# A change to a kernel

A Trainium2 kernel in Tile. Each change is traced through the code before it is run; then its result is given, and at the end why.

## The inputs

From the reference program:

~~~python
D_MODEL = 1024
BATCH = 1
SEQ = 256
DEPTH = 2
HEAD_DIM = 64
A_HEADS = 8
A_KV = 2
B_HEADS = 8
B_KV = 2
C_HEADS = 16
D_FF = 2816
GRID_W = 64
Q_BLOCK = 128
WINDOW = 128
NA_KH = 8
NA_KW = 16
ROPE_THETA = 10000.0
EPS = 1e-6
EVEN_IN = (A_HEADS + 2 * A_KV + B_HEADS + 2 * B_KV) * HEAD_DIM
EVEN_OUT = (A_HEADS + B_HEADS) * HEAD_DIM
ODD_IN = 3 * C_HEADS * HEAD_DIM
ODD_OUT = C_HEADS * HEAD_DIM
NEG_INF = -1e30
kernel_name = "hybrid_axial_window_neighbourhood_encoder"
_drawn_inputs = setup_inputs
def setup_inputs(seed: int = 0) -> dict:
    key = jax.random.key(seed)
    ks = iter(jax.random.split(key, 32))
    f32 = jnp.float32
    n_even = (DEPTH + 1) // 2
    n_odd = DEPTH // 2
    def w(shape, fan_in):
        return jax.random.normal(next(ks), shape, f32) * (fan_in ** -0.5)
    def gain(shape):
        return 1.0 + 0.1 * jax.random.normal(next(ks), shape, f32)
    return {
        "x": jax.random.normal(next(ks), (BATCH, SEQ, D_MODEL), f32),
        "ffn1_norm": gain((DEPTH, D_MODEL)),
        "ffn1_w_gate": w((DEPTH, D_MODEL, D_FF), D_MODEL),
        "ffn1_w_up": w((DEPTH, D_MODEL, D_FF), D_MODEL),
        "ffn1_w_down": w((DEPTH, D_FF, D_MODEL), D_FF),
        "mix_norm": gain((DEPTH, D_MODEL)),
        "ffn2_norm": gain((DEPTH, D_MODEL)),
        "ffn2_w_gate": w((DEPTH, D_MODEL, D_FF), D_MODEL),
        "ffn2_w_up": w((DEPTH, D_MODEL, D_FF), D_MODEL),
        "ffn2_w_down": w((DEPTH, D_FF, D_MODEL), D_FF),
        "even_w_in": w((n_even, D_MODEL, EVEN_IN), D_MODEL),
        "a_q_norm": gain((n_even, HEAD_DIM)),
        "a_k_norm": gain((n_even, HEAD_DIM)),
        "b_sink": 0.5 * jax.random.normal(next(ks), (n_even, B_HEADS), f32),
        "even_w_out": w((n_even, EVEN_OUT, D_MODEL), EVEN_OUT),
        "odd_w_qkv": w((n_odd, D_MODEL, ODD_IN), D_MODEL),
        "c_rel_bias": 0.1 * jax.random.normal(next(ks), (n_odd, C_HEADS, 2 * NA_KH - 1, 2 * NA_KW - 1), f32),
        "odd_w_out": w((n_odd, ODD_OUT, D_MODEL), ODD_OUT),
        "final_norm": gain((D_MODEL,)),
    }
def setup_inputs(seed=0):
    import zlib
    import numpy as np
    out = dict(_drawn_inputs(seed))
    spreads = {}
    factors = {'a_q_norm': 7.02, 'a_k_norm': 7.752, 'b_sink': 42.889, 'c_rel_bias': 3.317}
    for name, (base, spread) in spreads.items():
        noise = np.random.default_rng([zlib.crc32(name.encode()), seed]).standard_normal(out[name].shape)
        drawn = base * np.exp(spread * noise) if base else spread * noise
        out[name] = __import__('jax').numpy.asarray(drawn.astype(out[name].dtype))
    for name, factor in factors.items():
        out[name] = (out[name] * factor).astype(out[name].dtype)
    return out
~~~

## The kernel

This version passes the check below. Parts that the changes do not touch are left out, as marked.

~~~python
from contextlib import ExitStack
from functools import partial
import numpy as np
import concourse.bass as bass
import concourse.tile as tile
from concourse import mybir
F32 = mybir.dt.float32
F32R = mybir.dt.float32r
BF16 = mybir.dt.bfloat16
U16 = mybir.dt.uint16
AF = mybir.ActivationFunctionType
ALU = mybir.AluOpType
AX = mybir.AxisListType
PSUM = bass.MemoryType.PSUM
P = 128
T = 256
NT = 2
D = 1024
KD = D // P
FF = 2816
HD = 64
GRID_W = 64
ROWS = T // GRID_W
EPS = 1e-6
THETA = 10000.0
NEG = -1e30
SCALE = HD ** -0.5
FF_CHUNKS = [512, 512, 512, 512, 512]
FF_MIXED = 256
DOWN = {
    0: "p0 p1 p2 s3 p4 s5 p6 s7 p8 p10 p9",
    2: "p0 p2 p1 p3 s5 p4 s7 s8 p10 p6 p9",
    3: "p0 p2 s5 s3 p4 s8 p10 p6 p1 p9 p7",
    5: "p3 p0 s2 s5 p4 s1 p9 s7 s8 p6 p10",
}
SILUS = {0: 3, 2: 3, 3: 3, 5: 3}
FIT = {"wp": 7, "sum": 3}
RAWS = 3
RATE = {0: 0.6, 2: 0.68, 3: 0.51, 5: 0.68}
DOWN_RATE = {0: 1.24, 2: 1.38, 3: 1.32, 5: 1.2}
ENDS = {0: [0.43, 0], 2: [0.4, 1], 3: [0.34, 3], 5: [0.26, 2]}
EVEN_RATE = [0.38, 0.48, 0.48, 0.48, 0.5]
ODD_RATE = [0.51, 0.41, 0.51, 0.49, 0.51, 0.39, 0.49, 0.51]
HELD = 2
X_WAIT = 5
R_WAIT = 3
GLU_WAIT = 6
TURN_WAIT = [1, 16]
SUMS_AHEAD = {0: 3, 2: 3, 3: 3, 5: 4}
QUARTERS = {0: 3, 2: 3, 3: 3, 5: 4}
PLACES = {0: 2, 2: 2, 3: 2, 5: 3}
SUMS_WAIT = [8, 2]
SILU_WAIT = [3, 4, 2]
NAT_WAIT = 2
ROPE_WAIT = [3, 3]
KB_WAIT = {
    "a": [8, 7],
    "b": [8, 9],
}
KA_WAITS = [[1, 6], [0, 5]]
QA_WAIT = [9, 9]
ROWS, ROWS_WAIT = 4, 30
BIAS_WAIT, BIAS_GAP = 4, [0, 3]
EVEN_GAP = {
    "a": [2, 2, 2, 2, 2, 2, 2, 2],
    "b": [2, 2, 2, 3, 2, 2, 3, 2],
}
ODD_GAP = [[7, 4, 4, 4, 4, 4, 4, 4], [3, 3, 5, 3, 3, 3, 5, 4]]
EVEN_WAITS = {
    "a": [[2, 3, 4, 0], [0, 3, 3, 1, 1, 1], [2, 3, 4, 0], [0, 3, 3, 1, 1, 0], [2, 3, 2, 0], [0, 3, 3, 1, 0, 0], [3, 4, 3, 0], [1, 3, 3, 1, 3, 0]],
    "b": [[1, 3, 3, 0], [0, 3, 4, 0, 0, 1], [1, 3, 2, 1], [0, 3, 0, 0, 3, 2], [2, 3, 2, 2], [0, 3, 2, 0, 0, 1], [0, 3, 2, 0], [0, 2, 2, 0, 0, 1]],
}
ODD_WAITS = [
    [[2, 4, 5, 4], [4, 5, 5, 3, 1, 2], [2, 4, 5, 4], [2, 5, 5, 3, 3, 2], [2, 4, 5, 4], [2, 6, 3, 3, 1, 2], [2, 4, 7, 4], [2, 4, 6, 3, 0, 2]],
    [[0, 2, 4, 4], [4, 3, 3, 5, 0, 3], [0, 4, 4, 4], [4, 3, 3, 6, 0, 2], [0, 4, 4, 6], [4, 2, 3, 5, 0, 2], [0, 4, 4, 4], [4, 2, 1, 5, 0, 0]],
]
SEVEN = {
    0: {2: 3},
    2: {1: 2, 3: 2},
    3: {1: 2, 3: 2},
    5: {2: 3},
}
AHEAD_RATE = {
    0: 0.81,
    2: 0.62,
    3: 0.55,
    5: 0.6,
}
SEVEN_RATE = {
    0: 1.0,
    2: 1.09,
    3: 1.2,
    5: 1.08,
}
SEVEN_WAIT = {
    0: 22,
    2: 4,
    3: 5,
    5: 6,
}
SEVEN_GAP = {
    0: 2,
    2: 4,
    3: 2,
    5: 3,
}
WARM = 6
FILL = [1, 2]
SQ_WAIT = [4, 8]
AHEAD_START = 8
FIRST = [1, 1, 2, 2, 2]
FILLER = 96
HALF = [slice(0, HD), slice(HD, P)]
ROW = 224
BANKS = {"pj": 2, "s": 3, "o": 1, "tp": 2}
ORDERED = {
    mybir.EngineType.PE, mybir.EngineType.Activation, mybir.EngineType.DVE, mybir.EngineType.SP, mybir.EngineType.Pool
}
class Split:
    def __init__(self, raw, uses, last=False, narrow=False, kind="wp", then=None):
        self.raw, self.last, self.narrow, self.kind, self.then = raw, last, narrow, kind, then
        n = raw.shape[1]
        self.left = sum(uses[i % len(uses)] for i in range(n))
        self.parts, self.made = None, 0
    def step(self):
        return 1 if self.narrow else self.raw.shape[1]
class Piece:
    def __init__(self, split, i):
        self.split, self.i, self.w = split, i, split.raw.shape[-1]
def constants():
    f = np.float32
    def angles(pos, dim):
        inv = f(THETA) ** (-np.arange(0, dim, 2, dtype=f) / f(dim))
        a = pos.astype(f)[:, None] * inv[None, :]
        return np.cos(a), np.sin(a)
    pos = np.arange(T)
    c1, s1 = angles(pos, HD)
    cr, sr = angles(pos // GRID_W, HD // 2)
    cc, sc = angles(pos % GRID_W, HD // 2)
    ax_c = np.concatenate([cr, cr, cc, cc], 1)
    ax_s = np.concatenate([-sr, sr, -sc, sc], 1)
    ro_c = np.concatenate([c1, c1], 1)
    ro_s = np.concatenate([-s1, s1], 1)
    tab = np.stack([ax_c, ax_s, ro_c, ro_s, ro_c * f(SCALE), ro_s * f(SCALE)], 1)
    tab = tab.reshape(NT, P, 6, HD).transpose(1, 0, 2, 3).reshape(P, NT * 6 * HD)
    ident = np.eye(P, dtype=f)
    q = np.arange(P)[:, None]
    k = np.arange(P)[None, :]
    far0 = np.where(k <= q, f(0), f(NEG))
    far1 = np.where(k >= q, f(0), f(NEG))
    col = np.arange(GRID_W)
    start = np.clip(col - 8, 0, GRID_W - 16)
    inside = (col[None, :] >= start[:, None]) & (col[None, :] < start[:, None] + 16)
    near = np.where(inside, f(0), f(NEG))
    near = np.concatenate([near, near], 0)[:, ::-1]
    mats = np.concatenate([ident, near], 1)
    far = np.concatenate([far0, far1], 1)
    return {
        "c_tab": np.ascontiguousarray(tab.astype(f)),
        "c_mats": np.ascontiguousarray(mats.astype(f)),
        "c_far": np.ascontiguousarray(far.astype(f)),
    }
def pairs(stage):
    return [({"p": "plain", "s": "strassen"}[o[0]], int(o[1:])) for o in DOWN[stage].split()]
class Stage:
    def __init__(self, n):
        self.n, self.hT, self.r = n, [[], []], [None, None]
class Trunk:
    def __init__(self, ctx, tc, a, out):
        self.ctx, self.tc, self.nc, self.a, self.out = ctx, tc, tc.nc, a, out
        pool = lambda name, bufs, **kw: ctx.enter_context(tc.tile_pool(name=name, bufs=bufs, **kw))
        self.one = pool("one", 1)
        self.ph = None
        self.raw = pool("raw", RAWS)
        self.wp = pool("wp", FIT["wp"])
        self.two = pool("two", 2)
        self.acc = pool("acc", 1, space=PSUM)
        self.n = 0
        self.rate = RATE[0]
        self.tasks, self.last, self.last_v = [], [], [[], []]
        self.units, self.whole, self.queue, self.due, self.half = self.plan(), [], [], 0, None
        self.live = {kind: 0 for kind in FIT}
        self.ahead = len(FIRST) - RAWS
        self.hts = {}
    def name(self, s):
        self.n += 1
        return f"{s}_{self.n}"
    def bank(self, tag):
        return self.acc.tile([P, 512], F32, tag=tag, name=self.name(tag), bufs=BANKS[tag])
    def t(self, shape, tag, bufs=1, dtype=F32):
        return self.ph.tile(shape, dtype, tag=tag, name=self.name(tag), bufs=bufs)
    def little(self, shape, tag, bufs=1):
        return self.two.tile(shape, F32, tag=tag, name=self.name(tag), bufs=bufs)
    def phase(self, body, *args):
        with self.tc.tile_pool(name=self.name("phase"), bufs=1, reuse_waits="tile") as self.ph:
            body(*args)
    def spawn(self, gen, wait=0):
        task = [wait, gen]
        self.tasks.append(task)
        return task
    def start(self, gen):
        task = self.spawn(gen)
        self.step(task)
        return task
    def step(self, task):
        try:
            task[0] = next(task[1])
        except StopIteration:
            self.tasks.remove(task)
            task[1] = None
    def finish(self, task):
        while task[1] is not None:
            self.tick(False)
    def tick(self, supply=True):
        self.low()
        for task in list(self.tasks):
            task[0] -= 1
            if task[0] <= 0 and task[1] is not None:
                self.step(task)
        if supply:
            self.due += self.rate
            n = self.whole[0].step() if self.whole else 1
            if self.due >= n and self.room():
                self.due = min(self.due - n, n)
                self.supply()
    def room(self):
        if not self.whole:
            return False
        split = self.whole[0]
        return split.made > 0 or self.live[split.kind] < FIT[split.kind]
    def plan(self):
        a = self.a
        def columns(w2d, spans, units=None, kind="narrow"):
            w = sum(n for _, n in spans)
            k = 0
            for nk in units or (4, 4):
                pieces, o = [], 0
                for c0, n in spans:
                    src = w2d[k * P : (k + nk) * P, c0 : c0 + n].rearrange("(k p) n -> p k n", p=P)
                    pieces.append(((slice(0, P), slice(0, nk), slice(o, o + n)), src))
                    o += n
                yield pieces, nk, w, [2], kind
                k += nk
        def ffn(n, l, stage):
            c0 = 0
            for ci, w in enumerate(FF_CHUNKS):
                first = stage == 0 and c0 == 0
                if ci in SEVEN[stage]:
                    for k in range(0, KD, 2):
                        pieces = []
                        for i, name in enumerate(("_w_gate", "_w_up")):
                            src = a[n + name][l][k * P : (k + 2) * P, c0 : c0 + w].rearrange("(k p) n -> p k n", p=P)
                            pieces.append(((slice(0, P), slice(0, 2), slice(i * w, i * w + w)), src))
                        yield pieces, 2, D, [2], "strassen" if k >= KD - 2 * SEVEN[stage][ci] else "wide"
                    c0 += w
                    continue
# ... lines 257 to 265 left out
            for i, (kind, pair) in enumerate(pairs(stage)):
                src = a[n + "_w_down"][l][2 * pair * P : 2 * (pair + 1) * P, :].rearrange("(k p) n -> p k n", p=P)
                uses = [2, 3 if stage == 5 and i >= len(pairs(stage)) - HELD else 2]
                yield [(slice(0, P), src)], 2, D, uses, "wide" if kind == "plain" else kind
        def even():
            w_in, w_out = a["even_w_in"][0], a["even_w_out"][0]
            for spans in ([(512, 256), (1280, 256)], [(768, 512)], [(0, 512)]):
                yield from columns(w_in, spans)
            for g in (1, 0):
                for nh in range(2):
                    pieces = []
                    for s in range(2):
                        r0 = g * 512 + s * 256
                        src = w_out[r0 : r0 + 256, nh * 512 : nh * 512 + 512].rearrange("(j p) n -> p j n", p=HD)
                        pieces.append((slice(64 * s, 64 * s + 64), src))
                    yield pieces, 4, 512, [2], "narrow"
        def odd():
            w_qkv, w_out = a["odd_w_qkv"][0], a["odd_w_out"][0]
            for g in range(2):
                for i in (1, 0, 2):
                    yield from columns(w_qkv, [(i * D + g * 512, 512)])
            for g in range(2):
                for nh in range(2):
                    src = w_out[g * 512 : g * 512 + 512, nh * 512 : nh * 512 + 512].rearrange("(j p) n -> p j n", p=P)
                    yield [(slice(0, P), src)], 4, 512, [2], "narrow"
# ... lines 291 to 296 left out
    def load(self):
# ... lines 298 to 301 left out
        if nk * w > 512:
            raw = self.raw.tile([P, nk, w], F32, tag="raw", name=self.name("raw"))
# ... lines 304 to 307 left out
        halves = lambda t: t.rearrange("p (a w) -> p a w", a=2)
        if kind == "strassen":
            self.coming(self.strassen(raw, halves))
        else:
            views = [halves(raw[:, k, :]) for k in range(nk)] if w == D else [raw[:, k : min(k + 2, nk), :] for k in range(0, nk, 2)]
            self.coming([Split(view, uses, view is views[-1], kind == "narrow") for view in views])
    def coming(self, splits):
        self.whole += splits
        self.queue += [Piece(split, i) for split in splits for i in range(split.raw.shape[1])]
    def strassen(self, raw, halves):
        add = lambda o, x, y: self.nc.vector.tensor_tensor(o, x, y, op=ALU.add)
        first, second = halves(raw[:, 0, :]), halves(raw[:, 1, :])
        b21, b22, b11, b12 = (t[:, i, :] for t in (first, second) for i in range(2))
        flat = raw.rearrange("p k n -> p (k n)")
        def two_sums():
            two = splits[2].raw = self.t([P, 2, 512], "two")
            add(two, second[:, 1:2, :].to_broadcast([P, 2, 512]), halves(flat[:, 512:1536]))
        def other_sums():
            add(b12, splits[2].raw[:, 1, :], b22)
            add(b11, b12, b21)
# ... lines 328 to 334 left out
    def supply(self):
# ... lines 336 to 340 left out
        if split.parts is None:
            if split.kind == "wp":
                split.parts = [self.wp.tile([P, 2, 512], F32R, tag=n, name=self.name(n)) for n in ("hi", "lo")]
# ... lines 344 to 353 left out
    def low(self):
# ... lines 355 to 360 left out
        if split.then is not None:
            split.then()
            split.then = None
        if split.last and sl.stop == split.raw.shape[1]:
            if self.ahead:
                self.ahead -= 1
            else:
                self.load()
    def take(self, n):
        while len(self.queue) < n:
            self.load()
        got, self.queue = self.queue[:n], self.queue[n:]
        return got
    def mm(self, ps, lh, piece, first, last, sl=slice(None), on=False):
        split = piece.split
        while split.made <= piece.i:
            self.supply()
        if self.half is not None and self.half[0] is split and self.half[1].stop > piece.i:
            self.low()
        (h, l), (wh, wl) = lh, (t[:, piece.i, sl] for t in split.parts)
# ... lines 381 to 387 left out
    def high_part(self, hi, src):
        self.nc.scalar.activation(hi, src, AF.Copy)
    def low_part(self, lo, src, hi):
        self.nc.vector.tensor_tensor(lo, src, hi.bitcast(F32), op=ALU.subtract)
    def rstd(self, ss, n, width):
        nc = self.nc
        v = self.two.tile([P, 8], F32, tag="var", name=self.name("var"))
        nc.vector.tensor_scalar(v[:, :n], ss, 1.0 / width, EPS, op0=ALU.mult, op1=ALU.add)
        r = self.two.tile([P, 8], F32, tag=f"rstd{n}", name=self.name("rstd"), bufs=4)
        nc.gpsimd.tensor_tensor(r[:, :n], v[:, :n], self.mhalf[:, :n], op=ALU.pow)
        return r
    def row_rstd(self, tt, dest):
        nc = self.nc
        ss = self.two.tile([P, 2], F32, tag="ss", name=self.name("ss"))
        for i in range(2):
            sq = self.one.tile([P, 512], F32, tag="sq", name=self.name("sq"))
            nc.scalar.activation(sq, self.x[tt][:, i * 512 : i * 512 + 512], AF.Square, accum_out=ss[:, i : i + 1])
            yield 1
        s = self.two.tile([P, 1], F32, tag="s1", name=self.name("s1"))
        nc.vector.tensor_tensor(s, ss[:, 0:1], ss[:, 1:2], op=ALU.add)
        dest[tt] = self.rstd(s, 1, D)[:, 0:1]
    def part_h(self, tb, tt, i, k, j):
        if (i, tt) not in self.hts:
            self.hts[i, tt] = [self.one.tile([P, KD, P], F32R, tag=f"hT{tt}{p}", name=self.name(f"t{p}")) for p in "hl"]
        hi, lo = (t[:, k, :] for t in self.hts[i, tt])
        gain = self.gains[:, i * KD + k : i * KD + k + 1]
        self.nc.scalar.activation(hi, tb[:, j * P : j * P + P], AF.Copy, scale=gain)
        return hi, lo
    def part_l(self, tb, tt, i, k, j, hl):
        gain = self.gains[:, i * KD + k : i * KD + k + 1]
        self.nc.vector.scalar_tensor_tensor(
            hl[1], tb[:, j * P : j * P + P], gain, hl[0].bitcast(F32), op0=ALU.mult, op1=ALU.subtract
        )
    def prepare(self, tt, i, half, dest):
        nc = self.nc
        tb = self.bank("tp")
        for j in range(4):
            b = half * 4 + j
            nc.tensor.transpose(tb[:, j * P : (j + 1) * P], self.x[tt][:, b * P : (b + 1) * P], self.ident)
        yield 1
        his = [self.part_h(tb, tt, i, half * 4 + j, j) for j in range(4)]
        yield 1
        for j, hl in enumerate(his):
            self.part_l(tb, tt, i, half * 4 + j, j, hl)
        dest += his
    def ready(self, tt):
        while len(self.now.hT[tt]) < KD:
            self.tick(False)
        return self.now.hT[tt]
    def rstd_of(self, tt):
        while self.now.r[tt] is None:
            self.tick(False)
        return self.now.r[tt]
    def turned(self, src, n=4):
        tb = self.bank("tp")
        for i in range(n):
            self.nc.tensor.transpose(tb[:, i * P : (i + 1) * P], src[:, i * P : (i + 1) * P], self.ident)
        return tb
    def turned_over(self, m, w):
        two = self.t([P, 512], "turned", 3)
        planes, back = (t.bitcast(U16)[:, : 2 * w] for t in (two, m))
        self.nc.scalar.copy(planes.rearrange("p (h c) -> p h c", h=2), back.rearrange("p (c h) -> p h c", h=2))
        yield TURN_WAIT[0]
        self.nc.sync.dma_start_transpose(back.rearrange("p (j t) -> p j t", t=P), planes)
        yield TURN_WAIT[1]
        self.nc.scalar.copy(planes.rearrange("p (c h) -> p h c", h=2), back.rearrange("p (h c) -> p h c", h=2))
        yield 1
        return two
    def split_psum(self, tb, n, tag, dest):
        hi = self.t([P, n, P], f"{tag}h", 1, F32R)
        lo = self.t([P, n, P], f"{tag}l", 1, F32R)
        flat = lambda t: t.rearrange("p a b -> p (a b)")
        self.high_part(flat(hi), tb[:, : n * P])
        yield 1
        self.low_part(flat(lo), tb[:, : n * P], flat(hi))
        dest += [(hi[:, i, :], lo[:, i, :]) for i in range(n)]
    def stack_q(self, tb, tag, bufs, dest):
        X = [self.t([P, 4 * P], f"{tag}{s}", bufs, F32R) for s in range(2)]
        for s in range(2):
            self.high_part(X[s][HALF[s]], tb[HALF[s]])
        yield 1
        for s in range(2):
            self.low_part(X[s][HALF[1 - s]], tb[HALF[s]], X[s][HALF[s]])
        dest += [[X[s][:, b * P : b * P + P] for s in range(2)] for b in range(4)]
    def stack_k(self, tb, Z, X):
        for s in range(2):
            self.high_part(Z[s][HALF[s]], tb[HALF[s]])
        yield 1
        for s in range(2):
            self.nc.gpsimd.tensor_copy(X[s][HALF[1 - s]], Z[s][HALF[s]].bitcast(F32))
            self.low_part(X[s][HALF[s]], tb[HALF[s]], Z[s][HALF[s]])
    def keys_tiles(self, shape, name, bufs=1):
        Z, X = ([self.t(shape, f"{name}{kind}{s}", bufs, F32R) for s in range(2)] for kind in "zx")
        for s in range(2):
            self.nc.gpsimd.memset(Z[s][HALF[1 - s]].bitcast(F32), 0.0)
        return Z, X
    def project(self, hT, pieces, tag):
        ps = self.bank(tag)
        n = len(pieces)
        for k in range(n):
            self.mm(ps[:, : pieces[k].w], hT[k], pieces[k], k == 0, k == n - 1)
        return ps
    def add_to_x(self, tt, sl, ps, scale, last=True):
        nxt = self.next
        if nxt.n < 6:
            yield 1
        x = self.x[tt][:, sl.start : sl.start + ps.shape[-1]]
        self.nc.vector.scalar_tensor_tensor(x, ps, scale, x, op0=ALU.mult, op1=ALU.add)
        if last:
            self.after(tt, sl, nxt)
    def first_gates(self, W):
        nc, now = self.nc, self.now
        ps = [self.bank("s") for _ in range(NT)]
        turned = []
        def turn(j):
            banks = [self.bank("pj" if j % 2 else "tp") for _ in range(NT)]
            for tt in range(NT):
                if j + tt == 1 and j == 0:
                    self.warm(FILL[0])
                for i in range(2):
                    k = 2 * j + i
                    nc.tensor.transpose(banks[tt][:, i * P : i * P + P], self.x[tt][:, k * P : k * P + P], self.ident)
            return banks
        def parts(j, banks):
            for tt in range(NT):
                now.hT[tt] += [self.part_h(banks[tt], tt, 0, 2 * j + i, i) for i in range(2)]
            for i in range(2):
                self.supply()
                for tt in range(NT):
                    self.part_l(banks[tt], tt, 0, 2 * j + i, i, now.hT[tt][2 * j + i])
                self.low()
        parts(0, turn(0))
        self.warm(FILL[1])
        self.due = -AHEAD_START * RATE[0]
        for tt in range(NT):
            self.spawn(self.row_rstd(tt, now.r), SQ_WAIT[tt])
        for j in range(KD // 2):
            if j + 1 < KD // 2:
                banks = turn(j + 1)
                parts(j + 1, banks)
            for k in (2 * j, 2 * j + 1):
                for tt in range(NT):
                    self.mm(ps[tt], now.hT[tt][k], W[k], k == 0, k == KD - 1)
        return ps
    def ffn(self):
        nc = self.nc
        self.rate = RATE[self.now.n]
        gT = [{}, {}]
        down = pairs(self.now.n)
        tasks = []
        paired = {2 * pair: [] for kind, pair in down if kind == "strassen"}
        sums, whole = {}, set()
        def silu(tt, w, g, s):
            yield 1
            nc.scalar.activation(s[:, :w], g[:, :w], AF.Silu, scale=self.rstd_of(tt))
        def glu(tt, f0, w, u, s):
            yield 1
            m = self.t([P, 512], "glu", 3)
            nc.vector.scalar_tensor_tensor(m[:, :w], u[:, :w], self.now.r[tt], s[:, :w], op0=ALU.mult, op1=ALU.mult)
            self.spawn(transposed(tt, f0, w, m), GLU_WAIT)
        def transposed(tt, f0, w, m):
            n = w // P
            tb = yield from self.turned_over(m, w)
            pairs = [f for f in range(f0, f0 + n) if f in paired and f + 1 < f0 + n]
            parts = []
            for f in pairs:
                yield from quarters(tt, f, tb, f - f0)
            if tt == 1 and f0 + n - 2 in pairs:
                n -= 1
            yield from self.split_psum(tb, n, f"g{tt}_{f0}_", parts)
            for j, part in enumerate(parts):
                gT[tt][f0 + j] = part
            if tt == 1:
                whole.update(pairs)
        def quarters(tt, f, tb, at):
            block = lambda i: tb[:, (at + i) * P : (at + i + 1) * P]
            if tt == 0:
                paired[f] = self.t([P, 4, P], "quarters", QUARTERS[self.now.n])
                nc.scalar.activation(paired[f][:, 0:2, :].rearrange("p a b -> p (a b)"), tb[:, at * P : (at + 2) * P], AF.Copy)
                return
            q = paired[f][:, 2:4, :].rearrange("p a b -> p (a b)")
            nc.scalar.activation(q, tb[:, at * P : (at + 2) * P], AF.Copy)
            yield 1
        def sums_of(f):
            while f not in whole:
                yield 1
            k = paired[f]
            d = k[:, 3:4, :].to_broadcast([P, 2, P])
            nc.vector.tensor_tensor(k[:, 2:4, :], d, k[:, 2:0:-1, :], op=ALU.subtract)
            nc.vector.tensor_tensor(k[:, 1, :], k[:, 2, :], k[:, 1, :], op=ALU.subtract)
            nc.vector.tensor_tensor(k[:, 0, :], k[:, 1, :], k[:, 0, :], op=ALU.add)
            yield SUMS_WAIT[0]
            hi, lo = (self.t([P, 4, P], f"k{p}", PLACES[self.now.n], F32R) for p in "hl")
            self.high_part(hi, k)
            yield SUMS_WAIT[1]
            self.low_part(lo, k, hi)
            sums[f] = [(hi[:, i, :], lo[:, i, :]) for i in (3, 2, 1, 0)]
        K = []
        sevens = SEVEN[self.now.n]
        most = max(sevens.values())
        def x_sums():
            yield SEVEN_WAIT[self.now.n]
            gap = SEVEN_GAP[self.now.n]
            X = []
            for tt in range(NT):
                while len(self.now.hT[tt]) < KD:
                    yield 1
                x = self.t([P, 2, 512], ("shi", "slo")[tt], FIT["sum"], F32R).bitcast(F32)
                X.append(x.rearrange("p a (k t) -> p (a k) t", t=P)[:, : 2 * most, :])
                hi, lo = (t.bitcast(F32)[:, KD - 2 * most :, :] for t in self.hts[self.now.n, tt])
                nc.vector.tensor_tensor(X[tt], hi, lo, op=ALU.add)
                yield gap
            k0, k1, k2, k3 = (X[tt][:, i::2, :] for tt in range(NT) for i in range(2))
            for o, x, y, op in [
                (k2, k3, k2, ALU.subtract), (k3, k3, k1, ALU.subtract), (k1, k2, k1, ALU.subtract), (k0, k1, k0, ALU.add)
            ]:
                nc.vector.tensor_tensor(o, x, y, op=op)
                yield gap
            places = [(f"g0_{sum(FF_CHUNKS[:ci]) // P}_", FF_CHUNKS[ci] // P) for ci in range(max(sevens), len(FF_CHUNKS))]
            places = [(tag, n, 1) for tag, n in places[:2]] + [("k", 4, PLACES[self.now.n])] * 2
            for (tag, n, bufs), k in zip(places, (k0, k1, k2, k3)):
                hi, lo = (self.t([P, n, P], tag + p, bufs, F32R)[:, :most, :] for p in "hl")
                self.high_part(hi, k)
                yield gap
                self.low_part(lo, k, hi)
                K.append([(hi[:, q, :], lo[:, q, :]) for q in range(most)])
        def seven_gates(f0, w, pairs7):
            while len(K) < 4:
                self.tick(False)
            self.rate = SEVEN_RATE[self.now.n]
            h, M, c = self.now.hT, {}, {}
            op = nc.vector.tensor_tensor
            def copy():
                c["m"] = self.t([P, 512], "glu", 3)
                nc.scalar.activation(c["m"], M["1"], AF.Copy)
                yield 1
            def common():
                yield 1
                while "m" not in c:
                    yield 1
                w = self.t([P, 512], "silu", SILUS[self.now.n])
                op(w, M["6"], c["m"], op=ALU.add)
                yield 1
                y = self.t([P, 512], "glu", 3)
                op(y, M["5"], w, op=ALU.subtract)
                yield 1
                nc.vector.scalar_tensor_tensor(w, M["7"], -1.0, w, op0=ALU.mult, op1=ALU.add)
                c["y"], c["w"] = y, w
            def first_gate():
                yield 1
                while "m" not in c:
                    yield 1
                s = self.t([P, 512], "silu", SILUS[self.now.n])
                op(s, M["00"], c["m"], op=ALU.add)
                yield SILU_WAIT[0]
                nc.scalar.activation(s, s, AF.Silu, scale=self.now.r[0])
                c["s"] = s
            def up(tt, o, u, s):
                nc.vector.scalar_tensor_tensor(o, u, self.now.r[tt], s, op0=ALU.mult, op1=ALU.mult)
                self.spawn(transposed(tt, f0, w, o), GLU_WAIT)
                yield 1
            def rest():
                yield 1
                while "s" not in c or "w" not in c:
                    yield 1
                y, z, m = c["y"], c["w"], c["m"]
                op(y, M["01"], y, op=ALU.add)
                yield 1
                tasks.append(self.start(up(0, y, y, c["s"])))
                yield 1
                op(m, M["10"], z, op=ALU.add)
                yield 1
                op(z, M["5"], z, op=ALU.subtract)
                yield 1
                if "11" in M:
                    op(z, M["11"], z, op=ALU.add)
                yield SILU_WAIT[1]
                nc.scalar.activation(m, m, AF.Silu, scale=self.now.r[1])
                yield SILU_WAIT[2]
                tasks.append(self.start(up(1, m, z, m)))
            def product(name, lh, piece, first, last):
                self.mm(M[name], lh, piece, first, last)
            n7 = KD // 2 - pairs7
            M.update((name, self.bank(tag)) for name, tag in [("00", "s"), ("01", "s"), ("10", "s")])
            if n7:
                M["11"] = self.bank("o")
            for q in range(KD // 2):
                k, first, last = 2 * q, q == n7, q == KD // 2 - 1
                if q < n7:
                    pieces = self.take(4)
                    for i in range(2):
                        for n, piece in enumerate(pieces[2 * i : 2 * i + 2]):
                            for tt in range(NT):
                                product(f"{tt}{n}", h[tt][k + i], piece, k + i == 0, tt == n == 1 and i == 1 and q + 1 == n7)
                    continue
                b11, b21, b22, t7, t5, t8, t6 = self.take(7)
                if first:
                    for task in tasks:
                        self.finish(task)
                    M.update((name, self.bank(tag)) for name, tag in [("1", "pj"), ("5", "pj"), ("7", "tp")])
                    M["6"] = self.bank("tp" if n7 else "o")
                j = q - (KD // 2 - most)
                product("1", h[0][k + 1], b11, first, last)
                if last:
                    self.start(copy())
                product("00", h[0][k], b21, q == 0, last)
                if last:
                    tasks.append(self.start(first_gate()))
                product("01", K[0][j], b22, q == 0, last)
                product("7", K[3][j], t7, first, last)
                product("5", K[2][j], t5, first, last)
                product("10", h[1][k], t8, q == 0, last)
                product("6", K[1][j], t6, first, last)
            self.start(common())
            tasks.append(self.start(rest()))
        f0 = 0
        self.spawn(x_sums())
        for ci, w in enumerate(FF_CHUNKS):
            if ci in sevens:
                seven_gates(f0, w, sevens[ci])
                f0 += w // P
                continue
            self.rate = (AHEAD_RATE if ci + 1 in sevens else RATE)[self.now.n]
            tags = ["pj", "s", "s", "pj"] if ci - 1 in sevens else ["s", "s", "pj", "pj"]
            G = self.take(KD)
            S = []
            if self.now.n + ci == 0:
                both = self.first_gates(G)
            for tt in range(NT):
                g = both[tt] if self.now.n + ci == 0 else self.project(self.ready(tt), G, tags[tt])
                S.append(self.t([P, 512], "silu", SILUS[self.now.n]))
                self.start(silu(tt, w, g, S[tt]))
            U = self.take(KD)
            for tt in range(NT):
                u = self.project(self.now.hT[tt], U, tags[NT + tt])
                tasks.append(self.start(glu(tt, f0, w, u, S[tt])))
            f0 += w // P
        def ask(i):
            if i < len(down) and down[i][0] == "strassen":
                self.spawn(sums_of(2 * down[i][1]))
        w, V = FF_MIXED, self.take(KD)
        for i in range(SUMS_AHEAD[self.now.n]):
            ask(i)
        for tt in range(NT):
            both = self.project(self.now.hT[tt], V, "s")
            s = self.t([P, 512], "silu", SILUS[self.now.n])
            self.start(silu(tt, w, both, s))
            tasks.append(self.start(glu(tt, f0, w, both[:, w:], s)))
        W = {}
        parts = [[slice(0, 512), slice(512, 1024)] for _ in range(NT)]
        if self.next.n == 6:
            self.last_gain = self.t([P, D], "last_gain")
            self.nc.sync.dma_start(self.last_gain, self.a["final_norm"].partition_broadcast(P))
            parts[1] = [slice(0, 512), slice(512, 896), slice(896, 1024)]
        Y = [[self.bank(("o", "pj")[i] if tt == 0 else "s") for i in range(2)] for tt in range(NT)]
        begun = set()
        def use(f, tt, sl, last=False, to=None):
            while f not in gT[tt]:
                self.tick(False)
            i = sl.start // 512
            at = slice(sl.start % 512, (sl.stop - 1) % 512 + 1)
            if to is not None:
                self.mm(to, gT[tt][f], W[f][i], f == held[0], last, at)
                return
            self.mm(Y[tt][i][:, at], gT[tt][f], W[f][i], (tt, i) not in begun, last, at)
            begun.add((tt, i))
        M = {}
        def seven(pair, first, last):
            b11, b21, b22, t7, t5, t8, t6 = self.take(7)
            if first:
                for task in tasks:
                    self.finish(task)
                self.rate = DOWN_RATE[self.now.n]
            f = 2 * pair
            while f not in sums:
                self.tick(False)
            def temp(name, tag, lh, piece):
                if first:
                    M[name] = self.bank(tag)
                self.mm(M[name], lh, piece, first, last)
            d3, d1, d2, d4 = sums[f]
            temp("1", "pj", gT[0][f + 1], b11)
            if last:
                M["c"] = self.t([P, 512], "silu", SILUS[self.now.n])
                nc.scalar.activation(M["c"], M["1"], AF.Copy, scale=0.5)
            self.mm(Y[0][0], gT[0][f], b21, False, False)
            self.mm(Y[0][1], d4, b22, False, False)
            temp("7", "tp", d3, t7)
            temp("5", "s", d1, t5)
            self.mm(Y[1][0], gT[1][f], t8, False, False)
            temp("6", "tp", d2, t6)
        def combine():
            op = nc.vector.scalar_tensor_tensor
            x = lambda tt, i: self.x[tt][:, i * 512 : i * 512 + 512]
            more = lambda o, y: nc.vector.tensor_tensor(o, o, y, op=ALU.add)
            c = M["c"]
            op(x(0, 0), M["1"], 0.5, x(0, 0), op0=ALU.mult, op1=ALU.add)
            yield 1
            v = self.t([P, 512], "silu", SILUS[self.now.n])
            op(v, M["6"], 0.5, c, op0=ALU.mult, op1=ALU.add)
            yield 1
            w = self.t([P, 512], "glu", 3)
            op(w, M["7"], -0.5, v, op0=ALU.mult, op1=ALU.add)
            yield 1
            y = self.t([P, 512], "silu", SILUS[self.now.n])
            op(y, M["5"], 0.5, v, op0=ALU.mult, op1=ALU.subtract)
            yield 1
            more(x(0, 1), y)
            z = self.t([P, 512], "glu", 3)
            yield 1
            op(z, M["5"], 0.5, w, op0=ALU.mult, op1=ALU.subtract)
            yield 1
            more(x(1, 0), w)
            yield 1
            more(x(1, 1), z)
        order = [i for i, (kind, _) in enumerate(down) if kind == "strassen"]
        for i, (kind, pair) in enumerate(down[:-HELD]):
            ask(i + SUMS_AHEAD[self.now.n])
            if kind == "strassen":
                seven(pair, i == order[0], i == order[-1])
                if i == order[-1]:
                    self.start(combine())
                    self.rate, self.due = ENDS[self.now.n]
                continue
            for f in (2 * pair, 2 * pair + 1):
                W[f] = self.take(2)
                for tt in range(NT):
                    for half in range(2):
                        use(f, tt, slice(half * 512, half * 512 + 512))
        if self.next.n == 6:
            last = [self.t([P, 2, 512], "shi", FIT["sum"], F32R) for _ in range(NT)]
            self.last = [t.bitcast(F32).rearrange("p a w -> p (a w)") for t in last]
        held = [f for _, pair in down[-HELD:] for f in (2 * pair, 2 * pair + 1)]
        for f in held:
            W[f] = self.take(2)
        for tt in range(NT):
            for sl in parts[tt]:
                to = self.bank("tp")[:, : sl.stop - sl.start] if sl.start > 512 else None
                for f in held:
                    use(f, tt, sl, f == held[-1], to)
                self.start(self.add_to_x(tt, sl, Y[tt][sl.start // 512] if to is None else to, 0.5))
    def attend(self, qT, has_q, kT, v, has_v, tag, dest, gap, waits, norm, sink=None, bias=None, scale=None):
        nc = self.nc
        pT, sums, exs = {}, {}, {}
        def pair(tt, b0, s):
            wait = iter(waits[tt * 4 + b0 + s])
            if s == 0:
                sums[tt, b0] = self.little([P, 2, 2], "sums", 4)
                exs[tt, b0] = None if sink is None else self.little([P, 2, 2], "es", 4)
            e = exs[tt, b0]
            S = self.scores(tt, b0, s, qT(tt), kT, sink is not None)
            yield next(wait)
            src, m, by = self.maxima(S, tt, b0, s, sink, bias, scale)
            if e is not None:
                nc.gpsimd.tensor_tensor(e[:, s, :], sink[:, s * 4 + b0 : s * 4 + b0 + 2], m, op=ALU.add)
            yield next(wait)
            p = self.exps(src, m, by, sums[tt, b0][:, s, :])
            if e is not None:
                nc.scalar.activation(e[:, s, :], e[:, s, :], AF.Exp)
            self.normalise(p, sums[tt, b0][:, s, :], None if e is None else e[:, s, :], norm)
            yield next(wait)
            tb = self.transposed(p)
            yield next(wait)
            pT[tt, b0, s] = self.t([P, 2, 2, P], "pt", 4)
            flat = pT[tt, b0, s].rearrange("p a b c -> p (a b c)")
            nc.scalar.activation(flat, tb, AF.Copy)
            if s == 0:
                return
            yield next(wait)
            O = self.bank("o")[:, : 2 * P]
            while not has_v():
                yield 1
            self.weigh(O, b0, v, pT[tt, b0, 0], pT[tt, b0, 1])
            yield next(wait)
            yield from self.split_psum(O, 2, f"{tag}{tt}{b0}", dest[tt])
        for tt in range(NT):
            for b0 in (0, 2):
                for s in range(2):
# ... lines 866 to 868 left out
                    yield gap[tt * 4 + b0 + s]
        while len(dest[NT - 1]) < 4:
            yield 1
    def weigh(self, O, b0, v, *pT):
        for i in range(2):
            for kc in range(2):
                for s in range(2):
                    self.nc.tensor.matmul(
                        O[64 * s : 64 * s + 64, i * P : i * P + P],
                        v(b0 + i, s, kc),
                        pT[s][:, i, kc, :],
                        start=(kc == 0),
                        stop=(kc == 1),
                    )
    def scores(self, tt, b0, s, qT, kT, masked):
        nc = self.nc
        S = self.bank("s").rearrange("p (h k) -> p h k", h=2)
        for i in range(2):
            q, (kz, kx) = qT[b0 + i][s], kT(b0 + i)
            nc.tensor.matmul(S[:, i, :], q, kz[s], start=True, stop=False)
            nc.tensor.matmul(S[:, i, :], q, kx[s], start=False, stop=not masked)
            if masked:
                far = 1 - tt
                nc.tensor.matmul(S[:, i, far * P : far * P + P], self.ident16, self.far[tt], start=False, stop=True)
        return S
# ... lines 894 to 896 left out
        src, by = S, [1.0, 1.0]
# ... lines 898 to 919 left out
    def exps(self, src, m, by, sums):
        nc = self.nc
        p = self.t([P, 2, T], "p", 4) if src.space == PSUM else src
        for i in range(2):
            nc.scalar.activation(
                p[:, i, :], src[:, i, :], AF.Exp, bias=m[:, i : i + 1], scale=by[i], accum_out=sums[:, i : i + 1]
            )
        return p
    def normalise(self, p, sums, e, eng):
        nc = self.nc
        if e is not None:
            tot = self.little([P, 2], "tot", 6)
            nc.vector.tensor_tensor(tot, sums, e, op=ALU.add)
            sums = tot
        r = self.little([P, 2], "r", 6)
        nc.vector.reciprocal(r, sums)
        for i in range(2):
            eng.tensor_scalar(p[:, i, :], p[:, i, :], r[:, i : i + 1], 1.0, op0=ALU.mult, op1=ALU.mult)
    def transposed(self, p):
        nc = self.nc
        tb = self.bank("tp")
        for i in range(2):
            for kc in range(2):
                o = (i * 2 + kc) * P
                nc.tensor.transpose(tb[:, o : o + P], p[:, i, kc * P : kc * P + P], self.ident)
        return tb
# ... lines 946 to 949 left out
        def times(o, i, t):
            if r is None:
                eng.tensor_tensor(o, i, t, op=ALU.mult)
            else:
                eng.scalar_tensor_tensor(o, i, r, t, op0=ALU.mult, op1=ALU.mult)
# ... lines 955 to 967 left out
    def squares(self, x, n, r):
        sq = self.t([P, n, HD], f"sq{n}", 2)
        flat = lambda t: t.rearrange("p a b -> p (a b)")
        self.nc.scalar.activation(flat(sq), flat(x), AF.Square, scale=r)
        return sq
    def head_rstd(self, sq, n):
        ss = self.little([P, n], f"ssq{n}", 2)
        self.nc.vector.tensor_reduce(ss, sq, axis=AX.X, op=ALU.add)
        return self.rstd(ss, n, HD)[:, :n]
    def even(self, sink):
# ... lines 978 to 989 left out
        by = [None, None]
# ... lines 991 to 1030 left out
        def heads(g):
            return self.attend(
                lambda tt: qT[g][tt],
                lambda tt, b0: len(made[g]) > 2 + tt and all(task[1] is None for task in made[g][: 3 + tt]),
                lambda b: kT[g],
                lambda b, s, kc: vv[g][kc][:, s * HD : s * HD + HD],
# ... lines 1037 to 1045 left out
        def both():
            yield from heads("b")
            yield from heads("a")
        self.rate = next(rates)
        W = self.take(KD)
# ... lines 1051 to 1055 left out
        for g in "ba":
            self.rate = next(rates)
            W = self.take(KD)
# ... lines 1059 to 1064 left out
    def out_proj(self, oT, attention, rates):
        for g in range(2):
            self.rate = next(rates)
            W = self.take(8)
            for tt in range(NT):
                ps = [self.bank("pj") for _ in range(2)]
                for half in range(2):
                    while len(oT[g][tt]) < 2 * half + 2:
                        self.tick(False)
                    for nh in range(2):
# ... lines 1075 to 1080 left out
    def fetch_row(self, rel, n):
        row = self.row_pool.tile([P, 2, ROW], F32, tag="rows", name=self.name("rows"), bufs=ROWS)
        for j in range(2):
            off = 2 * n * 465 + (5 - j) * 31 - 48
            src = bass.AP(rel.tensor, rel.offset + off, [[1, 64], [465, 2], [1, 5 * 31 + 64]])
            self.nc.sync.dma_start(row[64 * j : 64 * j + 64, :, 0 : 5 * 31 + 64], src)
        self.rows.append(row)
    def first_rows(self, rel):
        for n in range(ROWS):
            yield ROWS_WAIT
            self.fetch_row(rel, n)
    def bias_tables(self, rel, tables, read):
        nc = self.nc
        yield BIAS_WAIT
        for n in range(8):
            while n >= 5 and read[n - 5] < 4 or n == 4 and read[1] < 2:
                yield 1
            bias = self.t([P, 2, 6, GRID_W], "bias", 5)
# ... lines 1099 to 1109 left out
    def odd(self, rel):
# ... lines 1111 to 1116 left out
        def bias(g, tt, b, s):
            read[4 * g + b] += 1
            return tables[4 * g + b][:, s, 2 - 2 * tt : 6 - 2 * tt, ::-1]
# ... lines 1120 to 1136 left out
        def values(tt, ps, vv):
            yield 1
            v = self.t([P, 512], f"ov{tt}", 2)
            nc.scalar.activation(v, ps, AF.Copy, scale=self.now.r[tt])
            vv.append(v)
        def heads(g, qT, kT, vv):
            return self.attend(
                lambda tt: qT[tt],
                lambda tt, b0: (
                    len(made[g]) > 2 + tt
                    and all(task[1] is None for task in made[g][: 3 + tt])
                    and len(tables) > 4 * g + b0 + 1
                ),
                lambda b: [[t[:, b, :] for t in tiles] for tiles in kT],
                lambda b, s, kc: vv[kc][:, (2 * b + s) * HD : (2 * b + s + 1) * HD],
                lambda: len(vv) == NT,
                f"ot{g}_",
                oT[g],
# ... lines 1155 to 1159 left out
        def both():
            yield from groups[0]
            while len(groups) == 1:
                yield 1
            yield from groups[1]
        for g in range(2):
# ... lines 1166 to 1168 left out
            for i in (1, 0, 2):
                self.rate = next(rates)
                W = self.take(KD)
# ... lines 1172 to 1183 left out
    def after(self, tt, sl, nxt):
        nc = self.nc
        if nxt.n < 6:
            half = sl.start // 512
            self.spawn(self.prepare(tt, nxt.n, half, nxt.hT[tt]), X_WAIT)
            if half == 1:
                self.spawn(self.row_rstd(tt, nxt.r), R_WAIT)
            return
        h, w = sl.start // 512, sl.stop - sl.start
# ... lines 1193 to 1195 left out
        v = self.two.tile([P, 1], F32, tag="last_v", name=self.name("v"), bufs=6)
        if (tt, h) in ((0, 1), (1, 0)):
            nc.scalar.activation(sq, x[:, sl], AF.Square, scale=D ** -0.5, accum_out=v)
        else:
            so_far = self.last_v[1][-1] if tt else EPS
            if tt and sl.start == 512:
                nc.vector.tensor_scalar(so_far, so_far, EPS, None, op0=ALU.add)
            nc.vector.tensor_tensor_reduce(sq[:, :w], x[:, sl], x[:, sl], 1.0 / D, so_far, ALU.mult, ALU.add, v)
# ... lines 1204 to 1216 left out
    def last_r(self, v):
        r = self.two.tile([P, 1], F32, tag="last_r", name=self.name("r"))
        self.nc.gpsimd.tensor_tensor(r, v, self.mhalf[:, 0:1], op=ALU.pow)
        return r
    def rows_out(self, tt, r, scaled):
        y = self.last[tt]
        self.nc.scalar.activation(y[:, scaled], y[:, scaled], AF.Copy, scale=r)
        out = self.out.rearrange("b s d -> (b s) d")[tt * P : tt * P + P, :]
        for queue, part in ((self.nc.sync, slice(512, D)), (self.nc.scalar, slice(0, 512))):
            queue.dma_start(out[:, part], y[:, part])
    def next_stage(self):
        self.now, self.next = self.next, Stage(self.next.n + 1)
    def tables(self):
        nc = self.nc
        yield 30
        self.tab = self.even_pool.tile([P, NT, 6, HD], F32, tag="tab", name="tab")
        nc.sync.dma_start(self.tab, self.a["c_tab"].rearrange("p (t i d) -> p t i d", t=NT, i=6))
        m16 = self.even_pool.tile([P, 4 * P], BF16, tag="m16", name="m16")
        nc.gpsimd.tensor_copy(m16[:, 0:P], self.ident)
        far = self.even_pool.tile([P, 2 * P], F32, tag="far", name="far")
# ... lines 1237 to 1242 left out
        gq = self.even_pool.tile([P, 2, HD], F32, tag="gq", name="gq")
        nc.sync.dma_start(gq[:, 0, :], self.a["a_q_norm"][0].partition_broadcast(P))
        nc.sync.dma_start(gq[:, 1, :], self.a["a_k_norm"][0].partition_broadcast(P))
        self.gtab = self.even_pool.tile([P, NT, 4, HD], F32, tag="gtab", name="gtab")
# ... lines 1247 to 1258 left out
    def run(self):
        nc, a, one = self.nc, self.a, self.one
        zeros = one.tile([P, 512], F32, tag="sq", name="zeros")
# ... lines 1262 to 1264 left out
        def warm(n):
            for _ in range(n):
                nc.tensor.matmul(nothing, zero16[:, :P], zero16, start=True, stop=True)
# ... lines 1268 to 1271 left out
        mats = self.mats = one.tile([P, 2 * P], F32, tag="mats", name="mats")
# ... lines 1273 to 1275 left out
        self.x = [one.tile([P, D], F32, tag=f"x{tt}", name=f"x{tt}") for tt in range(NT)]
        xin = a["x"].rearrange("b s d -> (b s) d")
        def load_x(queue, c0, c1):
            for tt in range(NT):
                queue.dma_start(self.x[tt][:, c0:c1], xin[tt * P : tt * P + P, c0:c1])
        self.next = Stage(0)
        def first():
# ... lines 1283 to 1285 left out
            nc.scalar.activation(warm, zeros[:, 0:1], AF.Silu)
            for n in range(len(FIRST)):
                if n == 1:
                    load_x(nc.sync, 256, 512)
# ... lines 1290 to 1295 left out
        with self.tc.tile_pool(name="tables", bufs=1, reuse_waits="tile") as self.even_pool:
# ... lines 1297 to 1302 left out
        with self.tc.tile_pool(name="rows", bufs=1, reuse_waits="tile") as self.row_pool:
# ... lines 1304 to 1310 left out
_INS = [
# ... lines 1312 to 1315 left out
def kernel(**inputs):
# ... lines 1317 to 1325 left out
    for n, v in {**given, **fixed}.items():
        arrays[f"in_{n}"] = v
        args[n] = nc.dram_tensor(f"in_{n}", v.shape, mybir.dt.from_np(v.dtype), kind="ExternalInput").ap()
    out = nc.dram_tensor("out_0", (1, T, D), F32, kind="ExternalOutput").ap()
# ... lines 1330 to 1335 left out
~~~

## The check

Each version is built for the chip and then run in the instruction-level simulator with its race detector on. The run must end, and the outputs must be finite and agree with the reference within bounds. A version can fail by a data race, a semaphore race, a deadlock, NaN or inf, wrong values, a read of memory that it has not written, or a refusal by the build. The simulator fills memory that was never written with NaN and refuses most reads of bytes that still belong to an earlier tile. Tile gives a tile its slot at its first write; tiles of one tag take their slots in the order in which the code first writes them, while other ready work may be reordered; a deadlock over slots is found when the kernel is built. The race detector takes semaphore waits and drains, with what follows from them, as order. Queue order serves between TensorE's matmuls and transposes, except in the row-tile case below; on another engine it does not order a compute instruction's write after an earlier compute instruction's read, whatever the distance. It also counts as data races, when nothing orders them, two engines on one PSUM bank and 32-partition quadrant, reads included; two matmuls from different row tiles of one tiling mode into one bank and quadrant; and two Pool instructions in which different Q7 cores both read or both write the same 16 partitions, the cores being counted from each operand's start partition. A wait on an engine's compute instruction covers its earlier compute instructions. Most reads of SBUF or PSUM bytes last written under another tensor's name are refused, padding included.

## Change 1, to the kernel above

~~~diff
--- before.py
+++ after.py
@@ -28,7 +28,7 @@
 FF_CHUNKS = [512, 512, 512, 512, 512]
 FF_MIXED = 256
 DOWN = {
-    0: "p0 p1 p2 s3 p4 s5 p6 s7 p8 p10 p9",
+    0: "p0 p2 s1 p4 s3 p6 s5 p8 s7 p10 p9",
     2: "p0 p2 p1 p3 s5 p4 s7 s8 p10 p6 p9",
     3: "p0 p2 s5 s3 p4 s8 p10 p6 p1 p9 p7",
     5: "p3 p0 s2 s5 p4 s1 p9 s7 s8 p6 p10",
@@ -48,6 +48,7 @@
 TURN_WAIT = [1, 16]
 SUMS_AHEAD = {0: 3, 2: 3, 3: 3, 5: 4}
 QUARTERS = {0: 3, 2: 3, 3: 3, 5: 4}
+FIRST_SUMS = {0: 4, 2: None, 3: None, 5: None}
 PLACES = {0: 2, 2: 2, 3: 2, 5: 3}
 SUMS_WAIT = [8, 2]
 SILU_WAIT = [3, 4, 2]
@@ -582,6 +583,10 @@
             yield SUMS_WAIT[1]
             self.low_part(lo, k, hi)
             sums[f] = [(hi[:, i, :], lo[:, i, :]) for i in (3, 2, 1, 0)]
+        asked = 0
+        def ask(i):
+            if i < len(down) and down[i][0] == "strassen":
+                self.spawn(sums_of(2 * down[i][1]))
         K = []
         sevens = SEVEN[self.now.n]
         most = max(sevens.values())
@@ -708,6 +713,10 @@
                 f0 += w // P
                 continue
             self.rate = (AHEAD_RATE if ci + 1 in sevens else RATE)[self.now.n]
+            if ci == FIRST_SUMS[self.now.n]:
+                asked = SUMS_AHEAD[self.now.n]
+                for i in range(asked):
+                    ask(i)
             tags = ["pj", "s", "s", "pj"] if ci - 1 in sevens else ["s", "s", "pj", "pj"]
             G = self.take(KD)
             S = []
@@ -722,11 +731,8 @@
                 u = self.project(self.now.hT[tt], U, tags[NT + tt])
                 tasks.append(self.start(glu(tt, f0, w, u, S[tt])))
             f0 += w // P
-        def ask(i):
-            if i < len(down) and down[i][0] == "strassen":
-                self.spawn(sums_of(2 * down[i][1]))
         w, V = FF_MIXED, self.take(KD)
-        for i in range(SUMS_AHEAD[self.now.n]):
+        for i in range(asked, SUMS_AHEAD[self.now.n]):
             ask(i)
         for tt in range(NT):
             both = self.project(self.now.hT[tt], V, "s")
~~~

### Trace

1. The diff, hunk by hunk.
 - `DOWN[0]` becomes `p0 p2 s1 p4 s3 p6 s5 p8 s7 p10 p9`. Pair 1 turns Strassen, so tags `quarters`, `kh`/`kl`, banks `M` and the weight order are touched.
 - `FIRST_SUMS` is new: 4 for stage 0, None otherwise.
 - `ask` moves earlier and `asked = 0` appears.
 - At `ci == 4` of stage 0 the first three asks are made before `take(KD)`.
 - The old loop starts at `asked`.

2. Names and stages. `ask` reads `down` and `sums_of`, both defined above it. `ci == None` never holds, so stages 2, 3 and 5 keep `range(0, SUMS_AHEAD)`. In stage 0 the late loop is `range(3, 3)`, empty, so nothing is asked twice. `ci = 4` is not in `SEVEN[0] = {2: 3}`, so its hunk is reached.

3. Blocks of pair 1. `paired` has keys 2, 6, 10, 14. Chunk 0 has f0=0, n=4, so `pairs = [2]`. For tt=1, `f0 + n - 2` is 2, n becomes 3 and `gT[1][3]` is never made. Who reads it? `seven` reads `gT[0][f + 1]`, `gT[0][f]` and `gT[1][f]`, that is 3, 2, 2. Pair 0 reads 0 and 1, which exist. No wait on a missing block arises.

4. Does the fourth `quarters` tile fit in `QUARTERS[0] = 3` slots? Tiles are first written by tt=0 in chunks 0, 1, 2, 3. The fourth (f=14) needs the f=2 tile released, whose last reader is `self.low_part(lo, k, hi)` in `sums_of(2)`. ACT is in `ORDERED`; were the f=14 activation emitted before `high_part` of `sums_of(2)`, ACT would wait on itself. The old place for the asks, after chunk 4, would do just that.

5. Tick counts. The tick inside `mm` is in left-out lines; rates near 0.5 piece per tick for pieces used twice, and near 1 for Strassen pieces used once, fit one tick per product. Let tick 0 be the start of `glu` for tt=0 in chunk 3. Tick 1 runs glu and spawns `transposed` with 6; tick 7 copies; tick 8 issues the DMA; `TURN_WAIT[1]` 16 gives tick 24 for the copy back; tick 25 writes the fourth tile. The tt=1 projection takes ticks 1 to 8, then `ask(2)` spawns `sums_of(2)`. Tick 9 emits its four subtract/add steps on DVE, as 2 is already in `whole`; tick 17 `high_part`; tick 19 `low_part`. The release precedes the new write by 6 ticks. With three ticks per product it would invert, which the rates contradict.

6. Correction to step 5: at tick 9 `sums_of` emits three DVE instructions, not four; the ticks stand.

7. `kh`/`kl`, `PLACES[0] = 2`. `x_sums` takes two, for K[2] and K[3], last read by TensorE in chunk 2. `sums_of(2)` takes the first slot at chunk 4, after those reads are emitted. `sums_of(6)` is asked at i=1 and takes the other. `sums_of(10)` is asked at i=3, after seven(1) at i=2; `sums_of(14)` at i=5, after seven(3) at i=4. Every reuse follows its readers.

8. PSUM. `order = [2, 4, 6, 8]`. At i=2 the Y banks are o, pj, s, s, begun by p0; M takes pj, tp, s, tp: totals o 1, pj 2, s 3, tp 2, equal to `BANKS`. Tasks are finished first, so glu readers of the mixed banks are emitted. Start falls at i=2 and stop at i=8.

9. Can `combine` now be late, with s7 directly before the held pairs? It starts at tick 0: x(0,0) at 0, x(0,1) at 4, x(1,0) at 6, x(1,1) at 7. Held products for tt=0, first half, take ticks 1 to 4; `add_to_x` writes at 5; `prepare` follows `X_WAIT` 5, at tick 10. The second half is prepared near 14. All reads of x come after the combine writes. M6 and M7 are read at ticks 1 and 2, before `prepare` wants a `tp` bank. Tags `silu` (c, v, y) fit 3.

10. Weights. `plan` and `ffn` both use `pairs(stage)`, so `take(7)` and `take(2)` match the yields. The rest of `strassen`, `load` and `supply` is left out; stage 5 has adjacent Strassen pairs and five of them, so this spacing asks no more of tag `two` or of kind `sum`. Space does not grow, and `g1_0_` shrinks to three blocks.

11. Engines and memory. No new operand form appears: activations and DVE operations on SBUF tiles. Tile supplies waits, so the reused slot carries no unordered access.

12. Weighing. The riskiest access is the f=14 write into the slot of f=2; it is closed by `if ci == FIRST_SUMS[self.now.n]`, which puts `low_part` at tick 19 against 25. The residual risk is the unseen tick rate, which would show as a slot deadlock. The forecast is that the version passes.

Verdict before the run: it passes the check (chance of passing: 87 in 100).

### Result

The version passed the check. It also gave the right result on a Trainium2 chip.

## Why change 1 passed

A near version deadlocked:

~~~text
DeadlockException: Deadlock detected!
Tile quarters_232_1075 (needed by I-1076, InstActivation from kernel.py::566) is waiting for a slot of tag 'quarters' of pool 'phase_3' (bufs=3); all of that tag's slots are held by quarters_105_525, quarters_151_717, quarters_204_954.
Tile raw_243_1128 (needed by I-1129, InstDMACopy from kernel.py::307) is waiting for a slot of tag 'raw' of pool 'raw' (bufs=3); all of that tag's slots are held by raw_211_977, raw_224_1042, raw_229_1064.
If the tiles on a line above must be live at the same time, raise bufs= for their tag or give some of them another tag.
[cut]
~~~

From that version to this one:

~~~diff
--- before.py
+++ after.py
@@ -49,4 +49,5 @@
 SUMS_AHEAD = {0: 3, 2: 3, 3: 3, 5: 4}
 QUARTERS = {0: 3, 2: 3, 3: 3, 5: 4}
+FIRST_SUMS = {0: 4, 2: None, 3: None, 5: None}
 PLACES = {0: 2, 2: 2, 3: 2, 5: 3}
 SUMS_WAIT = [8, 2]
@@ -583,4 +584,8 @@
             self.low_part(lo, k, hi)
             sums[f] = [(hi[:, i, :], lo[:, i, :]) for i in (3, 2, 1, 0)]
+        asked = 0
+        def ask(i):
+            if i < len(down) and down[i][0] == "strassen":
+                self.spawn(sums_of(2 * down[i][1]))
         K = []
         sevens = SEVEN[self.now.n]
@@ -709,4 +714,8 @@
                 continue
             self.rate = (AHEAD_RATE if ci + 1 in sevens else RATE)[self.now.n]
+            if ci == FIRST_SUMS[self.now.n]:
+                asked = SUMS_AHEAD[self.now.n]
+                for i in range(asked):
+                    ask(i)
             tags = ["pj", "s", "s", "pj"] if ci - 1 in sevens else ["s", "s", "pj", "pj"]
             G = self.take(KD)
@@ -723,9 +732,6 @@
                 tasks.append(self.start(glu(tt, f0, w, u, S[tt])))
             f0 += w // P
-        def ask(i):
-            if i < len(down) and down[i][0] == "strassen":
-                self.spawn(sums_of(2 * down[i][1]))
         w, V = FF_MIXED, self.take(KD)
-        for i in range(SUMS_AHEAD[self.now.n]):
+        for i in range(asked, SUMS_AHEAD[self.now.n]):
             ask(i)
         for tt in range(NT):
~~~

The risk is tag `quarters`, with `QUARTERS[0]` at 3. With pair 1 turned to Strassen, `paired` has four keys, 2, 6, 10 and 14, written first by the tt=0 blocks of chunks 0 to 3. The f=14 tile therefore needs f=2's slot, and the last reader of f=2 is `self.low_part(lo, k, hi)` in `sums_of(2)`.

The near version spawned that task only after chunk 4, whose four projections make 32 products, while chunk 3's `transposed` was already running. Its build stopped: `quarters_232_1075` wanted a slot while `quarters_105_525`, `quarters_151_717` and `quarters_204_954` held all three. By program order these are likely f=2, 6 and 10, with f=14 waiting; the message prints no f. The `raw` line is likely a follow-on of the stalled work.

`if ci == FIRST_SUMS[self.now.n]:` moves the asks to the start of chunk 4. `sums_of(2)` then emits its readers before the f=14 activation. `range(asked, SUMS_AHEAD[self.now.n])` prevents a second ask.

The rule is from the message and the check's statement: a slot is given at first write and is free only once its holder's uses are done.

The trace in hindsight. Steps 4 and 5 decided it: four tiles for three slots, and `low_part` at tick 19 against the new write at 25; both recount correctly. Step 5 rested on one tick per product, which lies in left-out lines. Its margin is thinner than its remark about three ticks suggests: two per product already put `low_part` at 27, past 25 (not run). The result settles that the order holds in the built program, and the near version's message confirms step 4's account of the old place. Step 10 leaned on stage 5 for the unseen supply lines; the pass closes that doubt for this version.

To carry over. When a schedule change adds one more live tile to a tag with fixed `bufs`, find the task that last reads the oldest tile and check that it is started and emitted before the new tile's first write, not merely before its own result is needed.
